# Expert weight streaming: down-projection loads of the static expert pass moved to the GpSimd DMA queue, with their own completion semaphores

A Trainium2 kernel in raw Bass, reviewed for correctness before it was run.

## The reference

~~~python
import jax, jax.numpy as jnp
from jax import lax
import numpy as np
D_MODEL = 1024
BATCH = 1
SEQ = 1024
DEPTH = 1
CHUNK = 64
Q_BLOCK = 2 * CHUNK
N_META = 16
HEAD_DIM = 64
MIX_WIDTH = D_MODEL
ATTN_WIDTH = MIX_WIDTH // 2
CONV_WIDTH = MIX_WIDTH - ATTN_WIDTH
N_ATTN_HEADS = ATTN_WIDTH // HEAD_DIM
N_MIX_GROUPS = MIX_WIDTH // HEAD_DIM
CONV_K = 3
SPLIT_SIZES = (ATTN_WIDTH, ATTN_WIDTH, ATTN_WIDTH, N_ATTN_HEADS, CONV_WIDTH, CONV_WIDTH, CONV_WIDTH)
IN_WIDTH = sum(SPLIT_SIZES)
N_GROUPS = 4
EXPERTS_PER_GROUP = 8
N_EXPERTS = N_GROUPS * EXPERTS_PER_GROUP
TOP_K = 2
D_EXPERT = D_MODEL // 2
MOE_BLOCK = 128
EPS = 1e-6
kernel_name = "hymba_fox_shortconv_hmoe_block"
def rmsnorm(x, g):
    xf = x.astype(jnp.float32)
    y = xf * lax.rsqrt(jnp.mean(xf * xf, axis=-1, keepdims=True) + EPS)
    return (y * g.astype(jnp.float32)).astype(x.dtype)
def forgetting_attention(q, k, v, f_logit):
    bsz, L, H, hd = q.shape
    Lp = -(-L // Q_BLOCK) * Q_BLOCK
    pad = Lp - L
    q = jnp.pad(q, ((0, 0), (0, pad), (0, 0), (0, 0)))
    k = jnp.pad(k, ((0, 0), (0, pad), (0, 0), (0, 0)))
    v = jnp.pad(v, ((0, 0), (0, pad), (0, 0), (0, 0)))
    log_f = jnp.pad(jax.nn.log_sigmoid(f_logit.astype(jnp.float32)), ((0, 0), (0, pad), (0, 0)))
    cum = jnp.cumsum(log_f, axis=1).transpose(0, 2, 1)
    pos = jnp.arange(Lp)
    nb = Lp // Q_BLOCK
    qb = q.reshape(bsz, nb, Q_BLOCK, H, hd).transpose(1, 0, 3, 2, 4)
    cqb = cum.reshape(bsz, H, nb, Q_BLOCK).transpose(2, 0, 1, 3)
    pb = pos.reshape(nb, Q_BLOCK)
    scale = HEAD_DIM ** -0.5
    def block(args):
        qi, ci, pi = args
        s = jnp.einsum('bhqd,bkhd->bhqk', qi, k, preferred_element_type=jnp.float32) * scale
        s = s + ci[..., None] - cum[:, :, None, :]
        s = jnp.where(pos[None, :] <= pi[:, None], s, -jnp.inf)
        p = jax.nn.softmax(s, axis=-1)
        return jnp.einsum('bhqk,bkhd->bqhd', p.astype(v.dtype), v)
    o = lax.map(block, (qb, cqb, pb))
    return o.transpose(1, 0, 2, 3, 4).reshape(bsz, Lp, H, hd)[:, :L]
def short_gated_conv(xc, b_gate, c_gate, w):
    u = c_gate * xc
    L = u.shape[1]
    up = jnp.pad(u, ((0, 0), (CONV_K - 1, 0), (0, 0)))
    z = sum(up[:, i:i + L] * w[i].astype(u.dtype) for i in range(CONV_K))
    return b_gate * z
def hierarchical_moe(h, w_rg, b_rg, w_re, b_re, w_gate, w_up, w_down):
    n_tok, d = h.shape
    g_prob = jax.nn.softmax((h @ w_rg).astype(jnp.float32) + b_rg.astype(jnp.float32), axis=-1)
    g_idx = jnp.argmax(g_prob, axis=-1)
    g_w = jnp.max(g_prob, axis=-1)
    e_logits = ((h @ w_re).astype(jnp.float32) + b_re.astype(jnp.float32)).reshape(n_tok, N_GROUPS, EXPERTS_PER_GROUP)
    e_logits = jnp.take_along_axis(e_logits, g_idx[:, None, None], axis=1)[:, 0]
    top_p, top_i = lax.top_k(jax.nn.softmax(e_logits, axis=-1), TOP_K)
    top_p = top_p / jnp.sum(top_p, axis=-1, keepdims=True)
    weights = g_w[:, None] * top_p
    expert = g_idx[:, None] * EXPERTS_PER_GROUP + top_i
    n_asg = n_tok * TOP_K
    flat_e = expert.reshape(-1)
    flat_tok = jnp.repeat(jnp.arange(n_tok), TOP_K)
    flat_w = weights.reshape(-1)
    order = jnp.argsort(flat_e)
    se, stok, sw = flat_e[order], flat_tok[order], flat_w[order]
    counts = jnp.bincount(flat_e, length=N_EXPERTS)
    starts = jnp.cumsum(counts) - counts
    padded = (counts + MOE_BLOCK - 1) // MOE_BLOCK * MOE_BLOCK
    pad_end = jnp.cumsum(padded)
    pad_start = pad_end - padded
    dest = pad_start[se] + (jnp.arange(n_asg) - starts[se])
    n_blocks = -(-n_asg // MOE_BLOCK) + N_EXPERTS
    rows = n_blocks * MOE_BLOCK
    xbuf = jnp.zeros((rows, d), h.dtype).at[dest].set(h[stok])
    blk_e = jnp.minimum(jnp.searchsorted(pad_end, jnp.arange(n_blocks) * MOE_BLOCK, side='right'), N_EXPERTS - 1)
    def expert_block(args):
        xb, e = args
        return (jax.nn.silu(xb @ w_gate[e]) * (xb @ w_up[e])) @ w_down[e]
    ybuf = lax.map(expert_block, (xbuf.reshape(n_blocks, MOE_BLOCK, d), blk_e)).reshape(rows, d)
    y = ybuf[dest] * sw[:, None].astype(h.dtype)
    return jax.ops.segment_sum(y, stok, num_segments=n_tok)
def setup_inputs(seed: int = 0) -> dict:
    key = jax.random.key(seed)
    ks = jax.random.split(key, 20)
    f32 = jnp.float32
    nrm = lambda k, shape, scale: jax.random.normal(k, shape, f32) * scale
    return {
        'x': nrm(ks[0], (BATCH, SEQ, D_MODEL), 1.0),
        'meta_tokens': nrm(ks[1], (N_META, D_MODEL), 1.0),
        'attn_norm': 1.0 + nrm(ks[2], (DEPTH, D_MODEL), 0.02),
        'w_in': nrm(ks[3], (DEPTH, D_MODEL, IN_WIDTH), D_MODEL ** -0.5),
        'b_forget': jax.random.uniform(ks[4], (DEPTH, N_ATTN_HEADS), f32, 1.0, 4.0),
        'conv_w': nrm(ks[5], (DEPTH, CONV_K, CONV_WIDTH), CONV_K ** -0.5),
        'mix_norm': 1.0 + nrm(ks[6], (DEPTH, MIX_WIDTH), 0.02),
        'w_out': nrm(ks[7], (DEPTH, MIX_WIDTH, D_MODEL), MIX_WIDTH ** -0.5),
        'ffn_norm': 1.0 + nrm(ks[8], (DEPTH, D_MODEL), 0.02),
        'w_router_group': nrm(ks[9], (DEPTH, D_MODEL, N_GROUPS), D_MODEL ** -0.5),
        'b_router_group': nrm(ks[10], (DEPTH, N_GROUPS), 0.01),
        'w_router_expert': nrm(ks[11], (DEPTH, D_MODEL, N_EXPERTS), D_MODEL ** -0.5),
        'b_router_expert': nrm(ks[12], (DEPTH, N_EXPERTS), 0.01),
        'w_gate': nrm(ks[13], (DEPTH, N_EXPERTS, D_MODEL, D_EXPERT), D_MODEL ** -0.5),
        'w_up': nrm(ks[14], (DEPTH, N_EXPERTS, D_MODEL, D_EXPERT), D_MODEL ** -0.5),
        'w_down': nrm(ks[15], (DEPTH, N_EXPERTS, D_EXPERT, D_MODEL), D_EXPERT ** -0.5),
        'final_norm': 1.0 + nrm(ks[16], (D_MODEL,), 0.02),
    }
def reference(x, meta_tokens, attn_norm, w_in, b_forget, conv_w, mix_norm, w_out, ffn_norm,
              w_router_group, b_router_group, w_router_expert, b_router_expert,
              w_gate, w_up, w_down, final_norm):
    bsz = x.shape[0]
    meta = jnp.broadcast_to(meta_tokens[None].astype(x.dtype), (bsz, N_META, D_MODEL))
    h = jnp.concatenate([meta, x], axis=1)
    L = h.shape[1]
    split_at = [int(s) for s in np.cumsum(SPLIT_SIZES)[:-1]]
    for l in range(DEPTH):
        z = rmsnorm(h, attn_norm[l])
        q, k, v, f_logit, xc, b_gate, c_gate = jnp.split(z @ w_in[l], split_at, axis=-1)
        f_logit = f_logit.astype(jnp.float32) + b_forget[l].astype(jnp.float32)
        heads = (bsz, L, N_ATTN_HEADS, HEAD_DIM)
        attn = forgetting_attention(q.reshape(heads), k.reshape(heads), v.reshape(heads), f_logit)
        attn = attn.reshape(bsz, L, ATTN_WIDTH)
        conv = short_gated_conv(xc, b_gate, c_gate, conv_w[l])
        mixed = jnp.concatenate([attn, conv.astype(attn.dtype)], axis=-1)
        mixed = rmsnorm(mixed.reshape(bsz, L, N_MIX_GROUPS, HEAD_DIM),
                        mix_norm[l].reshape(N_MIX_GROUPS, HEAD_DIM)).reshape(bsz, L, MIX_WIDTH)
        h = h + mixed @ w_out[l]
        z = rmsnorm(h, ffn_norm[l]).reshape(bsz * L, D_MODEL)
        ffn = hierarchical_moe(z, w_router_group[l], b_router_group[l], w_router_expert[l],
                               b_router_expert[l], w_gate[l], w_up[l], w_down[l])
        h = h + ffn.reshape(bsz, L, D_MODEL)
    out = rmsnorm(h, final_norm)
    return out[:, N_META:]
_drawn_inputs = setup_inputs
def setup_inputs(seed=0):
    import zlib
    import numpy as np
    out = dict(_drawn_inputs(seed))
    spreads = {}
    factors = {'ffn_norm': 3.03, 'b_router_group': 6.559, 'b_router_expert': 6.368, 'final_norm': 2.858}
    for name, (base, spread) in spreads.items():
        noise = np.random.default_rng([zlib.crc32(name.encode()), seed]).standard_normal(out[name].shape)
        drawn = base * np.exp(spread * noise) if base else spread * noise
        out[name] = __import__('jax').numpy.asarray(drawn.astype(out[name].dtype))
    for name, factor in factors.items():
        out[name] = (out[name] * factor).astype(out[name].dtype)
    return out
~~~

## The kernel before

This version passed the check below.

Parts that the change does not touch are left out, as marked.

~~~python
import concourse.bass as bass
from concourse import mybir
from contextlib import ExitStack
F32 = mybir.dt.float32
F32R = mybir.dt.float32r
BF16 = mybir.dt.bfloat16
I32 = mybir.dt.int32
ACT = mybir.ActivationFunctionType
ALU = mybir.AluOpType
AX = mybir.AxisListType
P = 128
SEQ, META, D = 1024, 16, 1024
L = SEQ + META
NT = SEQ // P
KD = D // P
HEADS, HD = 8, 64
PAIRS = HEADS // 2
AW, CW = 512, 512
Q0, K0, V0, F0, X0, B0, C0 = 0, 512, 1024, 1536, 1544, 2056, 2568
NG, EPG, NE, DE = 4, 8, 32, 512
EPS = 1e-6
NEG = -1e30
LN_AND_EXP = "natural_log_exp_and_others"
BLK = 96
OVB = 2 * SEQ // BLK // 2 * 2 + 2
NBLK = NE + OVB
UNITS, UNIT = 6, 2048
NB_LESS = SEQ // BLK
BANK = 512
CH = 348
LP = 3 * CH
CHUNKS = [(b * CH, CH) for b in range(3)]
class Chain:
    def __init__(self, eng, sem):
        self.eng, self.sem, self.base, self.n, self.off = eng, sem, 0, 0, None
    def link(self, ins):
        ins.then_inc(self.sem, 1)
        self.n += 1
        self.eng.wait_ge(self.sem, self.base + self.n if self.off is None else self.off + (self.base + self.n))
    def enter(self, i, per):
        self.base, self.n, self.off, self.per = self.base + self.n, 0, i * per, per
# ... lines 42 to 47 left out
class Core:
    def __init__(self, nc, ctx):
        self.nc, self.ctx, self.scope, self.spent = nc, ctx, ctx, []
    def sem(self, name):
        sem = self.scope.enter_context(self.nc.semaphore(name))
# ... lines 53 to 55 left out
    def sb(self, ctx, name, shape, dt):
        return ctx.enter_context(self.nc.sbuf_tensor(name, shape, dt))
    def ps(self, ctx, name, shape, dt=F32):
        return ctx.enter_context(self.nc.psum_tensor(name, shape, dt))
def constants(c, nc, begin):
# ... lines 61 to 63 left out
    with nc.Block() as block:
# ... lines 65 to 67 left out
        @block.gpsimd
        def _(pool):
            for buf, value in steps:
                nc.gpsimd.memset(buf[:], value).then_inc(made, 1)
            pool.wait_ge(made, len(steps))
            nc.gpsimd.affine_select(out=c.ident[:], in_=c.ident[:], compare_op=ALU.not_equal, fill=1.0, base=0,
                                    pattern=[[-1, P]], channel_multiplier=1)
# ... lines 75 to 90 left out
PASSES = 3 * KD
# ... lines 92 to 107 left out
def mixers(c, nc, x, meta_tokens, attn_norm, w_in, b_forget, conv_w, mix_norm):
    GR = [tile_groups(i) for i in range(NT)] * 2
    STEPS = 2 * NT
    before = [sum(len(g) for g in GR[:s]) for s in range(STEPS + 1)]
    NGR = before[-1]
    NPV = STEPS // 2
    TAPS = 3
    FT = CW // P
    assert FT == PAIRS
    WT = 6
    NEXT = WT
# ... lines 119 to 121 left out
    with ExitStack() as ctx:
# ... lines 123 to 148 left out
        F = {n: c.sem("f_" + n) for n in ("w_in", "w_hi", "w_lo", "multiplied", "y_done", "mag_done", "exp_done",
# ... lines 150 to 158 left out
        S = {n: c.sem("a_" + n) for n in names}
        raw_in = [c.sem(f"a_raw_in{s}") for s in range(2)]
        PIECES = 1 + NT
# ... lines 162 to 168 left out
        N = {n: c.sem("n_" + n) for n in ("gain_in", "squared", "logged", "rooted", "scaled", "turned", "hi", "lo", "mixg_in")}
# ... lines 170 to 173 left out
        def load_first_weights(sp, t):
            col = (Q0, K0)[t]
            sp.dma_start(raw[t][:], w_in[0, :, col:col + P].rearrange("(k p) n -> p k n", p=P)).then_inc(raw_in[t], 16)
        def begin(sp):
            load_piece(sp, 0)
# ... lines 179 to 194 left out
        OUTS = [halves, banks(s3), banks(pj), banks(pj), banks(pj), halves, halves]
        COLS = [q_cols, CHUNKS, CHUNKS, CHUNKS, CHUNKS, q_cols, q_cols]
# ... lines 197 to 201 left out
        with nc.Block() as block:
            @block.sync
            def _(sp):
                def load(i, t):
                    sp.wait_ge(S["split_lo"], i * WT + (t + 1))
                    col = (Q0, K0, V0, X0, C0, B0, Q0 + P, K0 + P)[t]
                    sp.dma_start(raw[t % 2][:], w_in[0, :, bass.ds(i * P + col, P)].rearrange("(k p) n -> p k n", p=P)
                                 ).then_inc(raw_in[t % 2], 16)
                for n in range(3, PIECES):
                    sp.wait_ge(N["scaled"], n - 2)
# ... lines 212 to 242 left out
            def _(act):
# ... lines 244 to 246 left out
                def split_high(i, t):
                    act.wait_ge(raw_in[t % 2], i * (16 * WT // 2) + 16 * (t // 2 + 1))
                    act.wait_ge(S["projected"], i * WT + (t + 1))
                    nc.scalar.activation(wh[t % 2][:], raw[t % 2][:], ACT.Copy).then_inc(S["split_hi"], 1)
                def root(n):
                    m, at = rows[n], slice(n, n + 1)
# ... lines 253 to 285 left out
                def pair(i, final):
                    def split(t):
                        split_high(i, t)
                    def projected(t):
# ... lines 290 to 372 left out
            def _(dve):
# ... lines 374 to 401 left out
                dve.wait_ge(F["w_hi"], 1)
                nc.vector.tensor_tensor(f_wl[:], f_w[:], f_wh[:].bitcast(F32), ALU.subtract).then_inc(F["w_lo"], 1)
                for n in range(PIECES):
                    if n == 1:
# ... lines 406 to 427 left out
                def pair(i, final):
                    def split(t):
                        split_low(i, t)
                    dve.wait_ge(S["q_hi"], i + 1)
                    nc.vector.scalar_tensor_tensor(out=qs[upper, 0, :], in0=pj[lower, 0:SEQ], scalar=HD ** -0.5,
                                                   in1=qs[lower, 0, :].bitcast(F32), op0=ALU.mult, op1=ALU.subtract)
                    nc.vector.scalar_tensor_tensor(out=qs[lower, 1, :], in0=pj[upper, 0:SEQ], scalar=HD ** -0.5,
                                                   in1=qs[upper, 1, :].bitcast(F32), op0=ALU.mult,
                                                   op1=ALU.subtract).then_inc(S["q_lo"], 1)
                    split(2)
                    dve.wait_ge(S["k_hi"], i + 1)
                    for h in range(2):
# ... lines 440 to 442 left out
                    last.then_inc(S["k_lo"], 1)
                    split(3)
                    dve.wait_ge(S["v_hi"], i + 1)
                    vt = s3[:, 0:SEQ].rearrange("p (t f) -> p t f", f=P)
# ... lines 447 to 453 left out
                    last.then_inc(S["v_lo"], 1)
                    split(4)
                    for s in range(STEPS + 2):
                        if s >= 2 and s <= STEPS:
                            dve.wait_ge(S["turned"], i * NGR + before[s - 1])
                            if s % 2 == 0:
                                nc.vector.tensor_copy(meta_probs[:], tp[0][:, 0:META]).then_inc(S["meta_kept"], 1)
                        if s < STEPS:
                            h, w = s // NT, width(s % NT)
                            dve.wait_ge(S["scored"], i * STEPS + (s + 1))
                            if s % NT == 0:
                                dve.wait_ge(S["cb_in"], i * 32 + (16 * h + 16))
                            if s % 2 == 0 and s >= 2:
                                dve.wait_ge(S["meta_kept"], i * NPV + s // 2)
                            dve.sem_inc(S["passed"], 1)
                            link(nc.vector.tensor_tensor_reduce(tp[s % 2][:, 0:w], s3[:, 0:w], cb[:, 0:w], 1.0, NEG,
                                                                ALU.add, ALU.max, top[:, s:s + 1]))
                            nc.vector.tensor_scalar(ntop[:, s:s + 1], top[:, s:s + 1], -1.0, None,
                                                    ALU.mult).then_inc(S["topped"], 1)
                        if s >= 3 and s % 2 == 1:
                            g = (s - 3) // 2
                            f = own_half[g // (NPV // 2)]
# ... lines 476 to 496 left out
                        if s == 6:
                            split(5)
                        if s == 9:
                            dve.wait_ge(S["x_copied"], i + 1)
# ... lines 501 to 503 left out
                        if s in (10, 11, 12):
                            t = s - 10
                            src = u[:, META - (TAPS - 1) + t:META - (TAPS - 1) + t + SEQ]
                            w = taps[:, bass.ds(i + t * FT, 1)]
                            if t == 0:
                                dve.wait_ge(S["u_done"], i + 1)
                                link(nc.vector.tensor_scalar(cv[:, 0:SEQ], src, w, None, ALU.mult))
                            else:
                                link(nc.vector.scalar_tensor_tensor(out=cv[:, 0:SEQ], in0=src, scalar=w,
                                                                    in1=cv[:, 0:SEQ], op0=ALU.mult, op1=ALU.add))
                        if s == 13 and not final:
                            split(NEXT)
                        if s == STEPS - 2:
                            dve.wait_ge(S["projected"], i * WT + 8)
                            nc.vector.tensor_tensor(cv[:, 0:SEQ], cv[:, 0:SEQ], pj[:, 0:SEQ], ALU.mult).then_inc(S["gated"], 1)
                        if s == STEPS:
# ... lines 520 to 522 left out
                            nc.vector.tensor_copy(tp[0][:, 0:SEQ].rearrange("p (t h f) -> p t h f", t=NT, h=2),
                                                  rden[:].rearrange("p (h t o) -> p t h o", h=2, o=1).to_broadcast(
                                                      [P, NT, 2, HD])).then_inc(S["rden_done"], 1)
                            if not final:
                                split(NEXT + 1)
                    def mix(value, root, col):
                        return nc.vector.scalar_tensor_tensor(
# ... lines 530 to 545 left out
            def _(pe):
# ... lines 547 to 582 left out
                for n in range(PIECES):
                    turn(n)
                    if n == 4:
                        pe.wait_ge(F["w_lo"], 1)
                        pe.wait_ge(N["lo"], 2 * 4)
                        forget(0, 0, 12)
# ... lines 589 to 600 left out
                def pair(i, final):
# ... lines 602 to 606 left out
                    def filler_parts(s):
                        if s not in filler or (final and filler[s][0] == NEXT):
                            return [None] * 3
                        t, a, b = filler[s]
                        n = len(GR[s - 1]) if 1 <= s <= STEPS else 1
                        ahead = 0 if a == 0 and s >= 1 else 1
                        cuts = [a, b, b, b] if s == 0 else [a, a + ahead, a + 3, b] if n >= 2 else [a, a + 2 * ahead, b, b]
                        return [(t, x, y) if x < y else None for x, y in zip(cuts, cuts[1:])]
                    def fill(part):
                        if part:
# ... lines 617 to 629 left out
                    for s in range(STEPS + 2):
# ... lines 631 to 638 left out
                        if s >= 1:
                            fill(parts[0])
                        if s >= 3 and s % 2 == 1:
                            g = (s - 3) // 2
                            h, ga = g // (NPV // 2), g % (NPV // 2)
# ... lines 644 to 646 left out
                            for kt in range(2 * ga + 2):
                                a = P if kt == 2 * ga + 1 else 0
                                for probs in (pth, ptl):
                                    nc.tensor.matmul(out[:, a:2 * P], v2[:, kt, h, :], probs[:, kt, a:2 * P],
                                                     start=kt == 0 and probs is pth, stop=False, skip_group_check=True)
                            nc.tensor.matmul(out, v2[:, NT, h, :], pth[:, NT, :], start=False, stop=False,
                                             skip_group_check=True)
                            nc.tensor.matmul(out, v2[:, NT, h, :], ptl[:, NT, :], start=False, stop=True,
                                             skip_group_check=True).then_inc(S["pv_done"], 1)
                        if 1 <= s <= STEPS:
                            r = s - 1
                            pe.wait_ge(S["probs"], i * STEPS + (r + 1))
                            for a, group in enumerate(GR[r]):
# ... lines 660 to 663 left out
                                for kt in group:
                                    if kt == "meta":
                                        pe.wait_ge(S["meta_kept"], i * NPV + (r + 1) // 2)
                                        for b, probs in enumerate((meta_probs[:], tp[1][:, 0:META])):
                                            mm = nc.tensor.transpose(pt[0:META, at + b * P:at + (b + 1) * P],
                                                                     probs, c.ident[:])
                                    else:
                                        mm = nc.tensor.transpose(pt[:, at:at + P],
                                                                 tp[r % 2][:, META + kt * P:META + (kt + 1) * P],
                                                                 c.ident[:])
                                    at += P
                                mm.then_inc(S["turned"], 1)
                                fill(parts[1 + a] if a < 2 else None)
                        elif s > STEPS:
                            pe.wait_ge(S["rden_done"], i + 1)
                            pe.wait_ge(S["pt_lo"], i * NGR + NGR)
                            for t in range(NT):
                                out = s3[:, 2 * BANK + t * P:2 * BANK + (t + 1) * P] if t < NT // 2 else \
                                    pt[:, (t - NT // 2) * P:(t - NT // 2 + 1) * P]
                                mm = nc.tensor.transpose(out, tp[0][:, t * P:(t + 1) * P], c.ident[:])
                            mm.then_inc(S["spread"], 1)
                            fill(parts[1])
                            fill(parts[2])
                        else:
                            fill(parts[1])
                            fill(parts[2])
# ... lines 690 to 699 left out
def output_projection(c, nc, x, w_out, ffn_norm, w_rg, b_rg, w_re, b_re):
    NR = NG + NE
    SLOTS = 4
    with ExitStack() as ctx:
        raw = [c.sb(ctx, f"o_raw{s}", [P, D], F32) for s in range(SLOTS)]
        wh = c.sb(ctx, "o_wh", [P, KD, D], F32R)
        wl = c.sb(ctx, "o_wl", [P, KD, D], F32R)
# ... lines 707 to 719 left out
        S = {n: c.sem("o_" + n) for n in ("w_hi", "w_lo", "m_hi", "m_lo", "multiplied", "h2_done", "squared", "z2_done",
                                          "turned", "t_copied", "logits", "logits_out", "blanked", "own_a", "passed")}
        raw_in = [c.sem(f"o_raw_in{s}") for s in range(SLOTS)]
        x_in = [c.sem(f"o_x_in{s}") for s in range(2)]
        stored = [c.sem(f"o_stored{s}") for s in range(2)]
# ... lines 725 to 734 left out
        ROUNDS = NT // 2
        with nc.Block() as block:
            @block.sync
            def _(sp):
                def weights(k):
                    if k >= SLOTS:
                        sp.wait_ge(S["w_lo"], k - SLOTS + 1)
                    sp.dma_start(raw[k % SLOTS][:], w_out[0, k * P:(k + 1) * P, :]).then_inc(raw_in[k % SLOTS], 16)
                for k in range(SLOTS):
                    weights(k)
# ... lines 745 to 766 left out
            @block.gpsimd
            def _(pool):
                for sem in c.spent:
                    pool.sem_clear(sem)
                nc.gpsimd.memset(blank[:], 0.0).then_inc(S["blanked"], 1)
                pool.wait_ge(S["blanked"], 1)
                for b in range(NE, NBLK):
                    pool.wait_ge(S["multiplied"], 2 + 1 + (b - NE) * (NT - 1) // OVB)
                    pool.dma_start(c.yrows[b * BLK:(b + 1) * BLK, :], blank[:]).then_inc(S["blank_out"], 16)
                pool.wait_ge(S["blank_out"], 16 * OVB)
            @block.scalar
            def _(act):
# ... lines 779 to 798 left out
                for k in range(KD):
                    act.wait_ge(raw_in[k % SLOTS], 16 * (k // SLOTS + 1))
                    nc.scalar.activation(wh[:, k, :], raw[k % SLOTS][:], ACT.Copy).then_inc(S["w_hi"], 1)
                with act.Fori(0, ROUNDS - 1) as i:
                    chain.enter(i, 4)
# ... lines 804 to 809 left out
            def _(dve):
# ... lines 811 to 830 left out
                for k in range(KD):
                    dve.wait_ge(S["w_hi"], k + 1)
                    nc.vector.tensor_tensor(wl[:, k, :], raw[k % SLOTS][:], wh[:, k, :].bitcast(F32),
                                            ALU.subtract).then_inc(S["w_lo"], 1)
                dve.wait_ge(small_in, 16 * 5)
                with dve.Fori(0, ROUNDS - 1) as i:
# ... lines 837 to 841 left out
            def _(pe):
# ... lines 843 to 874 left out
                for k in range(KD):
                    pe.wait_ge(S["w_lo"], k + 1)
                    for b in range(2):
                        mm = product(0, k, b)
# ... lines 879 to 884 left out
def route(c, nc, w_gate, w_up, w_down):
    with ExitStack() as ctx:
# ... lines 887 to 922 left out
        S = {n: c.sem("r_" + n) for n in ("made", "g_ready", "g_exp", "e_ready", "e_exp", "marked", "counted", "placed",
                                          "collected", "own")}
        tile4 = lambda ap: ap.rearrange("p t (g e) -> p t g e", e=EPG)
        with nc.Block() as block:
            @block.gpsimd
            def _(pool):
                nc.gpsimd.iota(iota_i[:], pattern=[[1, NE]], base=0, channel_multiplier=0)
                nc.gpsimd.iota(limits_i[:], pattern=[[BLK, NB_LESS]], base=BLK, channel_multiplier=0)
# ... lines 931 to 934 left out
            def _(sp):
                for e, kind, j in [(0, 0, 2), (0, 1, 3), (0, 2, 4), (0, 3, 5), (1, 0, 0), (1, 1, 1)]:
                    to, src = unit(c.raw[j], kind, e, w_gate, w_up, w_down)
                    sp.dma_start(to, src).then_inc(c.raw_in[j], 16)
            @block.scalar
            def _(act):
# ... lines 941 to 957 left out
            def _(dve):
                link = Chain(dve, S["own"]).link
                V = nc.vector
# ... lines 961 to 1029 left out
                link(V.tensor_copy(c.slot_of[:].rearrange("p (j t) -> p j t", j=2), slot[:]))
                link(V.tensor_tensor(ovcmp[:], ovend[:].rearrange("p (o e) -> p o e", o=1).to_broadcast([P, OVB, NE]),
                                     iota_e[:, 0:OVB].rearrange("p (b o) -> p b o", o=1).to_broadcast([P, OVB, NE]), ALU.is_le))
                link(V.tensor_reduce(ove_f[:], ovcmp[:], AX.X, ALU.add))
                link(V.tensor_scalar(ove_f[:], ove_f[:], float(NE - 1), None, ALU.min))
                link(V.tensor_copy(c.over_expert[:, 1:1 + OVB], ove_f[0:1, :]))
                link(V.tensor_scalar(pairs_f[:], ovend[:, NE - 1:NE], 1.0, 0.5, ALU.add, ALU.mult))
                link(V.tensor_tensor(ovcmp[:, 0, 0:OVB // 2 + 1], pairs_f[:, 0:1].to_broadcast([P, OVB // 2 + 1]),
                                     iota_e[:, 1:OVB // 2 + 2], ALU.is_ge))
                link(V.tensor_reduce(pairs_f[:], ovcmp[:, 0, 0:OVB // 2 + 1], AX.X, ALU.add))
                link(V.tensor_copy(c.over_expert[:, 1 + OVB:2 + OVB], pairs_f[0:1, :]))
                dve.wait_ge(S["collected"], 1)
                link(V.tensor_copy(lanes[:], p_lane[0:BLK, 0:NBLK + 1]))
                link(V.scalar_tensor_tensor(out=c.row_tokens[:], in0=p_tile[0:BLK, 0:NBLK + 1], scalar=float(P),
                                            in1=lanes[:], op0=ALU.mult, op1=ALU.add))
def unit(raw, j, e, w_gate, w_up, w_down):
    n, w = (DE, (w_gate, w_up)[j // 2]) if j < 4 else (D, w_down)
    half = UNIT // n
    rows = w[0, bass.ds(e, 1), :, :].rearrange("o (p k) n -> p (o k) n", p=P)
    return raw[:].rearrange("p (k n) -> p k n", n=n), rows[:, (j % 2) * half:(j % 2 + 1) * half, :]
def experts(c, nc, tag, pairs, block0, w_gate, w_up, w_down):
    dynamic = pairs is None
    RING = 4
    raw = c.raw
    with ExitStack() as ctx:
        wh = [c.sb(ctx, f"{tag}_wh{s}", [P, UNIT], F32R) for s in range(RING)]
        wl = [c.sb(ctx, f"{tag}_wl{s}", [P, UNIT], F32R) for s in range(RING)]
        xg = [c.sb(ctx, f"{tag}_xg{s}", [BLK, D], F32) for s in range(2)]
        xh = [c.sb(ctx, f"{tag}_xh{s}", [P, KD * BLK], F32R) for s in range(2)]
        xl = [c.sb(ctx, f"{tag}_xl{s}", [P, KD * BLK], F32R) for s in range(2)]
        ids = [c.sb(ctx, f"{tag}_ids{s}", [BLK, 1], I32) for s in range(2)]
        act_g = c.sb(ctx, tag + "_act_g", [BLK, DE], F32)
        hid = c.sb(ctx, tag + "_hid", [BLK, DE], F32)
        hh = c.sb(ctx, tag + "_hh", [P, DE // P * BLK], F32R)
        hl = c.sb(ctx, tag + "_hl", [P, DE // P * BLK], F32R)
        ys = [c.sb(ctx, f"{tag}_ys{s}", [BLK, D], F32) for s in range(2)]
        pg = c.ps(ctx, tag + "_pg", [BLK, BANK])
        pu = c.ps(ctx, tag + "_pu", [BLK, BANK])
        px = c.ps(ctx, tag + "_px", [P, D])
        phid = c.ps(ctx, tag + "_phid", [P, BANK])
        py = c.ps(ctx, tag + "_py", [BLK, D])
        S = {n: c.sem(f"{tag}_{n}") for n in ("w_hi", "w_lo", "unit_used", "x_turned", "x_hi", "x_lo",
                                              "silu_done", "h_done", "h_turned", "h_hi", "h_lo",
                                              "y_copied", "ids_ready", "passed")}
        raw_in = [c.sem(f"{tag}_raw_in{j}") for j in range(UNITS)] if dynamic else c.raw_in
        gathered = [c.sem(f"{tag}_gathered{s}") for s in range(2)]
        stored = [c.sem(f"{tag}_stored{s}") for s in range(2)]
        def tiles4(ap):
            return ap.rearrange("p (b n) -> p b n", n=4 * BLK)
        def banks4(ap):
            return ap.rearrange("p (b n) -> p b n", n=BANK)[:, :, 0:4 * BLK]
        FIRST, INNER, CLOSING = (2, 0, -4)
        GATE, UP, DOWN = (0, 1), (2, 3), (4, 5)
        def kinds(shift):
            return {FIRST: GATE + UP, INNER: GATE + UP + DOWN, CLOSING: DOWN}[shift]
        def rounds(eng, step):
            def prologue():
                step(0, 0, 0, FIRST)
                step(0, 1, 1, INNER)
            def inner(i):
                for u in range(2):
                    step(i, u, i * 2 + u, INNER)
            count = c.over_expert[0:1, 1 + OVB:2 + OVB]
            if not dynamic:
                c.more[eng] = eng.value_load(count, min_val=0, max_val=OVB // 2)
                prologue()
                with eng.Fori(1, pairs) as i:
                    inner(i)
                step(pairs, 0, pairs * 2, CLOSING)
                return
            n = c.more[eng]
            with eng.If(n > 0):
                prologue()
                with eng.If(n > 1):
                    with eng.Fori(1, n) as i:
                        inner(i)
                with eng.Else():
                    eng.nop()
                step(n, 0, n * 2, CLOSING)
            with eng.Else():
                eng.nop()
        def split(N, j):
            return N * UNITS + (UNITS + j + 1)
        def used(N, kind, shift=INNER):
            return N * UNITS + (RING + kind + shift + 1)
        def shift_of(N):
            return FIRST if isinstance(N, int) and N == 0 else INNER
        with nc.Block() as block:
            @block.sync
            def _(sp):
                def step(i, u, N, shift):
                    if dynamic:
                        e, behind = (None if drop else sp.value_load(c.over_expert[0:1, bass.ds(at, 1)], min_val=0, max_val=NE - 1)
                                     for at, drop in ((N + 1, shift == CLOSING), (N, shift == FIRST)))
                    else:
                        e, behind = N, N - 1
                    for kind in kinds(shift):
                        j = kind + shift
                        if not dynamic and (shift == FIRST or (isinstance(N, int) and N == 1 and j < 2)):
                            continue
                        if not (shift == FIRST or (isinstance(N, int) and N == 1 and j < 2)):
                            sp.wait_ge(S["w_lo"], split(N, j - UNITS))
                        to, src = unit(raw[j], kind, behind if kind in DOWN else e, w_gate, w_up, w_down)
                        sp.dma_start(to, src).then_inc(raw_in[j], 16)
                rounds(sp, step)
            @block.gpsimd
            def _(pool):
                def gather(slot, column, n):
                    nc.gpsimd.tensor_copy(ids[slot][:], c.row_tokens[:, column]).then_inc(S["ids_ready"], 1)
                    wait_apart(pool, S["ids_ready"], n, S["passed"])
                    nc.gpsimd.indirect_dma_start(out=xg[slot][:], out_offset=None, in_=c.z2rows[:, :],
                                                 in_offset=bass.IndirectOffsetOnAxis(ap=ids[slot][:, 0:1], axis=0)
                                                 ).then_inc(gathered[slot], 16)
                def step(i, u, N, shift):
                    if shift == FIRST:
                        gather(0, slice(block0, block0 + 1), 1)
                    if shift == CLOSING:
                        pool.wait_ge(gathered[0], i * 16 + 16)
                        return
                    pool.wait_ge(S["x_turned"], N + 1)
                    gather(1 - u, bass.ds(N + (block0 + 1), 1), N + 2)
                rounds(pool, step)
            @block.scalar
            def _(act):
                def high(N, u, j):
                    s = (UNITS * u + j) % RING
                    act.wait_ge(raw_in[j], N * 16 + (16 if j >= 2 else 0))
                    act.wait_ge(S["unit_used"], N * UNITS + (j + 1))
                    nc.scalar.activation(wh[s][:], raw[j][:], ACT.Copy).then_inc(S["w_hi"], 1)
                def x_high(N, u):
                    act.wait_ge(S["x_turned"], N + 2)
                    nc.scalar.activation(tiles4(xh[u][:]), banks4(px[:]), ACT.Copy).then_inc(S["x_hi"], 1)
                def y_out(i, u, k, down):
                    act.wait_ge(S["unit_used"], down)
                    act.wait_ge(stored[u], i * 16 + 16)
                    nc.scalar.activation(ys[u][:], py[:], ACT.Copy).then_inc(S["y_copied"], 1)
                    act.wait_ge(S["y_copied"], k + 2)
                    act.dma_start(c.yrows[bass.ds(k * BLK + block0 * BLK, BLK), :], ys[u][:]).then_inc(stored[u], 16)
                def step(i, u, N, shift):
                    if shift != CLOSING:
                        for kind in GATE:
                            high(N, u, kind + shift)
                        x_high(N, u)
                        for kind in UP:
                            high(N, u, kind + shift)
                    if shift == CLOSING:
                        for kind in DOWN:
                            high(N, u, kind + shift)
                    if not (isinstance(N, int) and N < 2):
                        y_out(i - 1, u, N - 2, used(N - 1, DOWN[1]))
                    if shift == INNER:
                        for kind in DOWN:
                            high(N, u, kind + shift)
                    if shift != CLOSING:
                        act.wait_ge(S["unit_used"], used(N, GATE[1], shift))
                        act.wait_ge(S["h_done"], N + 1)
                        nc.scalar.activation(act_g[:], pg[:], ACT.Silu).then_inc(S["silu_done"], 1)
                    if shift != FIRST:
                        act.wait_ge(S["h_turned"], N + 1)
                        if not (isinstance(N, int) and N == 1):
                            act.wait_ge(S["unit_used"], used(N - 1, DOWN[1]))
                        nc.scalar.activation(hh[:], phid[:, 0:DE // P * BLK], ACT.Copy).then_inc(S["h_hi"], 1)
                    if shift == CLOSING:
                        y_out(i - 1, 1, N - 1, used(N, DOWN[1], shift))
                        for u in range(2):
                            wait_apart(act, stored[u], i * 16 + 16, S["passed"])
                act.sem_inc(S["w_hi"], 2)
                rounds(act, step)
            @block.vector
            def _(dve):
                dve.sem_inc(S["w_lo"], UNITS + 2)
                dve.sem_inc(S["x_lo"], 1)
                dve.sem_inc(S["h_done"], 1)
                dve.sem_inc(S["h_lo"], 1)
                for u in range(2):
                    dve.sem_inc(stored[u], 16)
                dve.sem_inc(S["y_copied"], 1)
                def low(N, u, j):
                    s = (UNITS * u + j) % RING
                    dve.wait_ge(S["w_hi"], N * UNITS + (j + 1))
                    nc.vector.tensor_tensor(wl[s][:], raw[j][:], wh[s][:].bitcast(F32), ALU.subtract).then_inc(S["w_lo"], 1)
                def x_low(N, u):
                    dve.wait_ge(S["x_hi"], N + 1)
                    nc.vector.tensor_tensor(tiles4(xl[u][:]), banks4(px[:]), tiles4(xh[u][:]).bitcast(F32),
                                            ALU.subtract).then_inc(S["x_lo"], 1)
                def hidden(k):
                    dve.wait_ge(S["silu_done"], k + 2)
                    dve.wait_ge(S["unit_used"], used(k, UP[1], shift_of(k)))
                    dve.wait_ge(S["h_turned"], k + 1)
                    nc.vector.tensor_tensor(hid[:].rearrange("q (k p) -> q p k", p=P),
                                            act_g[:].rearrange("q (p k) -> q p k", p=P),
                                            pu[:].rearrange("q (p k) -> q p k", p=P), ALU.mult).then_inc(S["h_done"], 1)
                def step(i, u, N, shift):
                    if shift != CLOSING:
                        for kind in GATE:
                            low(N, u, kind + shift)
                    if shift != FIRST:
                        hidden(N - 1)
                    if shift != CLOSING:
                        x_low(N, u)
                        for kind in UP:
                            low(N, u, kind + shift)
                    if shift != FIRST:
                        for kind in DOWN:
                            low(N, u, kind + shift)
                        dve.wait_ge(S["h_hi"], N)
# ... lines 1236 to 1238 left out
            def _(pe):
# ... lines 1240 to 1250 left out
                def into_hidden(N, u, out, both, shift):
                    for kind in both:
                        s = (UNITS * u + kind + shift) % RING
                        pe.wait_ge(S["w_lo"], split(N, kind + shift))
                        for b in range(4):
                            k = (kind % 2) * 4 + b
# ... lines 1257 to 1260 left out
                def step(i, u, N, shift):
                    if shift == FIRST:
                        turn_x(0, 0, 16)
                    if shift != CLOSING:
                        pe.wait_ge(S["x_lo"], N + 2)
                        pe.wait_ge(S["silu_done"], N + 1)
                        into_hidden(N, u, pg, GATE, shift)
                    if shift != FIRST:
                        pe.wait_ge(S["h_done"], N + 1)
                        pe.wait_ge(S["h_lo"], N)
# ... lines 1271 to 1274 left out
                    if shift != CLOSING:
                        into_hidden(N, u, pu, UP, shift)
                        turn_x(N + 1, 1 - u, i * 16 + 16 * (u + 1))
                    if shift != FIRST:
                        pe.wait_ge(S["h_lo"], N + 1)
                        pe.wait_ge(S["y_copied"], N)
                        for kind in DOWN:
                            s = (UNITS * u + kind + shift) % RING
                            pe.wait_ge(S["w_lo"], split(N, kind + shift))
                            for b in range(2):
                                k = (kind - 4) * 2 + b
# ... lines 1286 to 1291 left out
def combine(c, nc, final_norm, out):
    RES = 4
    with ExitStack() as ctx:
# ... lines 1295 to 1298 left out
        S = {n: c.sem("e_" + n) for n in ("gain_in", "added", "summed", "squared", "logged", "rooted", "done")}
# ... lines 1300 to 1302 left out
        with nc.Block() as block:
            @block.gpsimd
            def _(pool):
                for t in range(NT):
                    for j in range(2):
# ... lines 1308 to 1333 left out
            def _(dve):
# ... lines 1335 to 1339 left out
                for t in range(NT):
                    for j, rest in ((0, c.mx[:, :, t * P:(t + 1) * P]), (1, flat(y[t][0][:]))):
# ... lines 1342 to 1344 left out
                        nc.vector.scalar_tensor_tensor(out=flat(y[t][0][:]), in0=flat(y[t][j][:]),
                                                       scalar=c.weight[:, j * NT + t:j * NT + t + 1], in1=rest,
                                                       op0=ALU.mult, op1=ALU.add).then_inc(S["added" if j == 0 else "summed"], 1)
                    if t >= 1:
                        finish(t - 1)
                finish(NT - 1)
def program(nc, x, meta_tokens, attn_norm, w_in, b_forget, conv_w, mix_norm, w_out, ffn_norm, w_router_group,
            b_router_group, w_router_expert, b_router_expert, w_gate, w_up, w_down, final_norm, out):
    with ExitStack() as ctx:
        c = Core(nc, ctx)
# ... lines 1355 to 1363 left out
        c.negcum = nc.dram_tensor("negcum", [HEADS, L], F32, kind="Internal").ap()
# ... lines 1365 to 1369 left out
        c.z2rows = nc.dram_tensor("z2rows", [SEQ, D], F32, kind="Internal").ap()
        c.yrows = nc.dram_tensor("yrows", [NBLK * BLK, D], F32, kind="Internal").ap()
        with ExitStack() as early:
# ... lines 1373 to 1378 left out
            output_projection(c, nc, x, w_out, ffn_norm, w_router_group, b_router_group, w_router_expert, b_router_expert)
        c.raw = [c.sb(ctx, f"raw{j}", [P, UNIT], F32) for j in range(UNITS)]
        c.raw_in = [c.sem(f"first_raw_in{j}") for j in range(UNITS)]
        route(c, nc, w_gate, w_up, w_down)
        c.more = {}
        experts(c, nc, "m", NE // 2, 0, w_gate, w_up, w_down)
        experts(c, nc, "x", None, NE, w_gate, w_up, w_down)
        combine(c, nc, final_norm, out)
_INS = ["x", "meta_tokens", "attn_norm", "w_in", "b_forget", "conv_w", "mix_norm", "w_out", "ffn_norm", "w_router_group",
        "b_router_group", "w_router_expert", "b_router_expert", "w_gate", "w_up", "w_down", "final_norm"]
def kernel(**inputs):
    import numpy as _np
# ... lines 1391 to 1395 left out
    for name in _INS:
        a = _np.ascontiguousarray(inputs[name])
        arrays[f"in_{name}_dram"] = a
        args.append(nc.dram_tensor(f"in_{name}_dram", a.shape, _mybir.dt.from_np(a.dtype), kind="ExternalInput").ap())
    out = nc.dram_tensor("out_0_dram", (1, SEQ, D), F32, kind="ExternalOutput").ap()
# ... lines 1401 to 1404 left out
~~~

## The change

In the static pass over the 32 experts, the sync engine issued every weight load. The change leaves the gate and up loads there and has GpSimd issue the two down-projection units of each step, next to the token gather it already issues. These units signal a new semaphore pair, `down_in`, and the scalar engine waits on it before splitting them. The dynamic overflow pass keeps its old path.

~~~diff
--- before.py
+++ after.py
@@ -1071,8 +1071,9 @@
         S = {n: c.sem(f"{tag}_{n}") for n in ("w_hi", "w_lo", "unit_used", "x_turned", "x_hi", "x_lo",
                                               "silu_done", "h_done", "h_turned", "h_hi", "h_lo",
                                               "y_copied", "ids_ready", "passed")}
         raw_in = [c.sem(f"{tag}_raw_in{j}") for j in range(UNITS)] if dynamic else c.raw_in
+        down_in = [c.sem(f"{tag}_down_in{s}") for s in range(2)]
         gathered = [c.sem(f"{tag}_gathered{s}") for s in range(2)]
         stored = [c.sem(f"{tag}_stored{s}") for s in range(2)]
         def tiles4(ap):
             return ap.rearrange("p (b n) -> p b n", n=4 * BLK)
@@ -1124,8 +1125,10 @@
                     else:
                         e, behind = N, N - 1
                     for kind in kinds(shift):
                         j = kind + shift
+                        if not dynamic and kind in DOWN:
+                            continue
                         if not dynamic and (shift == FIRST or (isinstance(N, int) and N == 1 and j < 2)):
                             continue
                         if not (shift == FIRST or (isinstance(N, int) and N == 1 and j < 2)):
                             sp.wait_ge(S["w_lo"], split(N, j - UNITS))
@@ -1142,19 +1145,28 @@
                                                  ).then_inc(gathered[slot], 16)
                 def step(i, u, N, shift):
                     if shift == FIRST:
                         gather(0, slice(block0, block0 + 1), 1)
+                    if not dynamic and shift != FIRST:
+                        for kind in DOWN:
+                            j = kind + shift
+                            pool.wait_ge(S["w_lo"], split(N, j - UNITS))
+                            to, src = unit(raw[j], kind, N - 1, w_gate, w_up, w_down)
+                            pool.dma_start(to, src).then_inc(down_in[kind - 4], 16)
                     if shift == CLOSING:
                         pool.wait_ge(gathered[0], i * 16 + 16)
                         return
                     pool.wait_ge(S["x_turned"], N + 1)
                     gather(1 - u, bass.ds(N + (block0 + 1), 1), N + 2)
                 rounds(pool, step)
             @block.scalar
             def _(act):
-                def high(N, u, j):
+                def high(N, u, j, shift):
                     s = (UNITS * u + j) % RING
-                    act.wait_ge(raw_in[j], N * 16 + (16 if j >= 2 else 0))
+                    if not dynamic and shift != FIRST and j - shift in DOWN:
+                        act.wait_ge(down_in[j - shift - 4], N * 16)
+                    else:
+                        act.wait_ge(raw_in[j], N * 16 + (16 if j >= 2 else 0))
                     act.wait_ge(S["unit_used"], N * UNITS + (j + 1))
                     nc.scalar.activation(wh[s][:], raw[j][:], ACT.Copy).then_inc(S["w_hi"], 1)
                 def x_high(N, u):
                     act.wait_ge(S["x_turned"], N + 2)
@@ -1167,20 +1179,20 @@
                     act.dma_start(c.yrows[bass.ds(k * BLK + block0 * BLK, BLK), :], ys[u][:]).then_inc(stored[u], 16)
                 def step(i, u, N, shift):
                     if shift != CLOSING:
                         for kind in GATE:
-                            high(N, u, kind + shift)
+                            high(N, u, kind + shift, shift)
                         x_high(N, u)
                         for kind in UP:
-                            high(N, u, kind + shift)
+                            high(N, u, kind + shift, shift)
                     if shift == CLOSING:
                         for kind in DOWN:
-                            high(N, u, kind + shift)
+                            high(N, u, kind + shift, shift)
                     if not (isinstance(N, int) and N < 2):
                         y_out(i - 1, u, N - 2, used(N - 1, DOWN[1]))
                     if shift == INNER:
                         for kind in DOWN:
-                            high(N, u, kind + shift)
+                            high(N, u, kind + shift, shift)
                     if shift != CLOSING:
                         act.wait_ge(S["unit_used"], used(N, GATE[1], shift))
                         act.wait_ge(S["h_done"], N + 1)
                         nc.scalar.activation(act_g[:], pg[:], ACT.Silu).then_inc(S["silu_done"], 1)
~~~

## The check

The check is the build for the chip, then a run in the instruction-level simulator with its race detector on. The run must end, and the outputs must be finite and agree with the reference within bounds. The ways it can end:

A. it passes
B. a data race: two accesses to the same memory (SBUF, PSUM or DRAM) that nothing orders, a PSUM bank conflict among them
C. a semaphore race: a wait that different increments can meet, or an increment or clear that is not ordered with a wait and can change what the wait sees
D. deadlock or hang: instructions wait on each other for ever, whether the build finds the cycle, the simulator stops, or the run times out
E. NaN or inf turns up in an output or on the way
F. wrong values: finite, but they differ from the reference by more than the check allows
G. a read of memory that was never written or still holds another tile's data, or an access out of bounds
H. the build refuses the kernel: no space, an operand or instruction that the hardware rules do not allow, or a check of the builder such as low-precision accumulation
I. the chip stops the program with an error

## The review, before the run

**Unit numbering.** Step 0 uses slots j=2..5. Steps 1..31 use j=0..5, with down in 4 and 5. Closing step 32 uses j=0,1 for the last expert's down. `w_lo` starts at 8, so after the low split of (N, j) it stands at 8 + 6N + j − 1 = 6N + j + 7, which is `split(N, j)`.

**raw[4], raw[5], and raw[0], raw[1] at closing (the riskiest reuse).** The writer is now the Pool DMA; the readers are `high` on ACT and `low` on DVE.
- Pool waits `pool.wait_ge(S["w_lo"], split(N, j - UNITS))`, meaning the low split of (N−1, j) is done.
- That split waited on `w_hi`, so the ACT read is also done.
- ACT had waited for the earlier DMA, so write-after-write is ordered too.
- N=1, j=4: the wait is 11, and w_lo is 8+3 after (0,2), (0,3), (0,4). Correct.
- Closing, j=0: the wait is 193 = 8+185, reached exactly after (31,0). The last sync load of raw[0], at step 31, was consumed by that split.

**down_in counts.** There is one increment of 16 per slot per step N=1..32. ACT waits `down_in[j - shift - 4] >= N * 16`: 16 at N=1 and 512 at N=32. The index is j−4 for INNER and j for CLOSING, which matches Pool's `down_in[kind - 4]`. The next increment is issued only after the `w_lo` that follows ACT's wait, so two loads on one semaphore never overlap.

**raw_in counts.** Slots 4 and 5 get only the routing phase's load, and only step 0 waits on them (16). Slots 2 and 3 stand at 16(N+1). Slots 0 and 1 stand at 16N through N=31. Closing no longer waits on raw_in. The sync skip and the ACT branch select the same units.

**Deadlock through Pool's in-order stream (least trusted).** The gather for N+1 now sits behind the waits for low(N−1,4) and low(N−1,5).
- Those splits need the down loads that Pool issued in step N−1 before its gather, slots freed by the gate matmuls of step N−1, and `y_out(N-3)`, which needs the down matmuls of step N−2.
- `x_high(N-1)` needs `turn_x(N-1)`, which PE issues in step N−2.
- PE first needs the gather for N+1 at `turn_x(N + 1, ...)`, late in step N. None of the above depends on that point, so there is no cycle; the gather is only issued later.
- At startup, step 0 gathers tokens 0 and 1 before any down wait. low(0,5) needs only the routing loads and x0.

**xg and ids reuse.** The `x_turned >= N+1` wait still precedes each gather for N+1, unchanged. The closing `gathered[0]` wait is 272 = 17 gathers × 16.

**Addresses and legality.** Pool's source expert is `N - 1`, as `behind` was on sync; the range is 0..31. Each unit is 128 partitions with 8 KiB contiguous per partition, fp32 to fp32 with no cast, so few descriptors. A register-held offset on a plain Pool DMA is new in the visible code. The Trainium skill's "DMA: Bandwidth & Descriptors" lists plain DMAs among GpSimd's uses and names no rule against it. Each DMA has one wait in front, as on sync.

**Semaphore supply.** Four more are allocated, two of them unused in the dynamic pass. Mixer semaphores appear to belong to the earlier scope, cleared through `c.spent`. The visible tail comes to roughly a hundred against the 256 on the core, of which some are reserved, though the omitted lines prevent an exact count.

**Dynamic pass.** Every new branch is guarded by `not dynamic`. Its first loads into the shared `raw` come after the static block ends, and ACT has consumed every Pool load by then.

**Numerics.** The bytes, splits and matmul order are the same. No bounds or uninitialised reads change.

A 88%, B 2%, C 2%, D 3%, E 0.5%, F 1%, G 0.5%, H 2.5%, I 0.5%

Forecast: A.

## The result

The version failed with a semaphore race.

~~~text
SemaphoreRace: Activation (I-4857) waits for semaphore $223 m_down_in0 >= 496, which can be met by Pool (I-4649) (incremented it to 496) and also by Pool (I-4674) (incremented it to 512): on hardware the wait may pass after either.
~~~

## The repair

A later version passed the same check. Against the failing version:

~~~diff
--- before.py
+++ after.py
@@ -1067,18 +1067,19 @@
         pu = c.ps(ctx, tag + "_pu", [BLK, BANK])
         px = c.ps(ctx, tag + "_px", [P, D])
         phid = c.ps(ctx, tag + "_phid", [P, BANK])
         py = c.ps(ctx, tag + "_py", [BLK, D])
         S = {n: c.sem(f"{tag}_{n}") for n in ("w_hi", "w_lo", "unit_used", "x_turned", "x_hi", "x_lo",
                                               "silu_done", "h_done", "h_turned", "h_hi", "h_lo",
                                               "y_copied", "ids_ready", "passed")}
         raw_in = [c.sem(f"{tag}_raw_in{j}") for j in range(UNITS)] if dynamic else c.raw_in
         down_in = [c.sem(f"{tag}_down_in{s}") for s in range(2)]
+        last_in = [c.sem(f"{tag}_last_in{s}") for s in range(2)]
         gathered = [c.sem(f"{tag}_gathered{s}") for s in range(2)]
         stored = [c.sem(f"{tag}_stored{s}") for s in range(2)]
         def tiles4(ap):
             return ap.rearrange("p (b n) -> p b n", n=4 * BLK)
         def banks4(ap):
             return ap.rearrange("p (b n) -> p b n", n=BANK)[:, :, 0:4 * BLK]
         FIRST, INNER, CLOSING = (2, 0, -4)
         GATE, UP, DOWN = (0, 1), (2, 3), (4, 5)
         def kinds(shift):
@@ -1145,30 +1146,32 @@
                                                  ).then_inc(gathered[slot], 16)
                 def step(i, u, N, shift):
                     if shift == FIRST:
                         gather(0, slice(block0, block0 + 1), 1)
                     if not dynamic and shift != FIRST:
                         for kind in DOWN:
                             j = kind + shift
                             pool.wait_ge(S["w_lo"], split(N, j - UNITS))
                             to, src = unit(raw[j], kind, N - 1, w_gate, w_up, w_down)
-                            pool.dma_start(to, src).then_inc(down_in[kind - 4], 16)
+                            pool.dma_start(to, src).then_inc(last_in[kind - 4] if shift == CLOSING else down_in[kind - 4], 16)
                     if shift == CLOSING:
                         pool.wait_ge(gathered[0], i * 16 + 16)
                         return
                     pool.wait_ge(S["x_turned"], N + 1)
                     gather(1 - u, bass.ds(N + (block0 + 1), 1), N + 2)
                 rounds(pool, step)
             @block.scalar
             def _(act):
                 def high(N, u, j, shift):
                     s = (UNITS * u + j) % RING
-                    if not dynamic and shift != FIRST and j - shift in DOWN:
+                    if not dynamic and shift == CLOSING:
+                        act.wait_ge(last_in[j - shift - 4], 16)
+                    elif not dynamic and shift == INNER and j in DOWN:
                         act.wait_ge(down_in[j - shift - 4], N * 16)
                     else:
                         act.wait_ge(raw_in[j], N * 16 + (16 if j >= 2 else 0))
                     act.wait_ge(S["unit_used"], N * UNITS + (j + 1))
                     nc.scalar.activation(wh[s][:], raw[j][:], ACT.Copy).then_inc(S["w_hi"], 1)
                 def x_high(N, u):
                     act.wait_ge(S["x_turned"], N + 2)
                     nc.scalar.activation(tiles4(xh[u][:]), banks4(px[:]), ACT.Copy).then_inc(S["x_hi"], 1)
                 def y_out(i, u, k, down):
~~~

## Which parts matter

Each of these was run through the same check:

- only the part of the repair at lines 1076 to 1076 (from `gathered = [c.sem(f"{tag}_gathered{s}") for s in range(2)]`) of the failing version: failed with a semaphore race, as before
- the repair without its part at lines 1154 to 1154 (from `pool.dma_start(to, src).then_inc(down_in[kind - 4], 16)`) of the failing version: failed with a semaphore race, as before
- the repair without its part at lines 1165 to 1165 (from `if not dynamic and shift != FIRST and j - shift in DOWN:`) of the failing version: deadlocked ("DeadlockException: Deadlock detected! / simulate(): machine quiescent with 8 timeline(s) still parked — deadlock: /   core 0 I-4874: parked on SemWait { wait: SyncWait { sync_type: semaphore, id: 223, ant_name: Some("m_down_in0"), wait_mode: sem_ge_imm, wait_value: Some(512), wait_reg: None }, receive_overhead_ns: 4 }")

## Why

**The fault.** In the static pass, `down_in` is indexed by kind, but Pool's guard before each load is indexed by raw slot:

- `pool.wait_ge(S["w_lo"], split(N, j - UNITS))`
- `pool.dma_start(to, src).then_inc(down_in[kind - 4], 16)`

For INNER steps the two agree. Kind 4 is always slot 4, so the guard for the next load on `down_in[0]` is the low split of the previous unit loaded on `down_in[0]`. That split comes after ACT's wait for the unit. With `low(N, j)` leaving `w_lo` at 6N + j + 7, the load of step N+1 waits for 6N + 11, which is exactly the low split of (N, 4).

At CLOSING, shift is −4, so kind 4 goes to slot 0. The guard becomes `split(32, -6)` = 193, which is the low split of (31, 0). It protects raw[0] correctly. The semaphore is still `down_in[0]`, however, and its previous user is unit (31, 4), whose low split leaves `w_lo` at 197. Nothing holds the closing load back from 193 to 197.

**How the message arises.** Steps N=1..31 each add 16, so the load of step 31 takes `down_in0` to 31·16 = 496. The closing load takes it to 512.

ACT's wait for 496 is `act.wait_ge(down_in[j - shift - 4], N * 16)` at N=31. In ACT's step 31 that wait comes after `high` of units 0 and 1, `x_high`, `high` of units 2 and 3, and `y_out`. Once ACT and DVE have split (31, 0), Pool may issue the closing load while ACT has yet to reach the 496 wait. Pool's other waits in between, on `x_turned` and on the gather's ids, do not require ACT to have passed it either.

Nor does Pool wait for its own step-31 load to land. Both increments can therefore meet the wait, which is what the tool names. The same arithmetic puts `down_in[1]` in the same position: the guard is 194 where 198 would be needed. The message shows only `m_down_in0`.

**The repair.** The closing loads get semaphores of their own:

- Pool signals `last_in[kind - 4] if shift == CLOSING else down_in[kind - 4]`.
- ACT waits `act.wait_ge(last_in[j - shift - 4], 16)` at closing.

Now `down_in` carries only INNER loads, each ordered behind the previous wait, and each `last_in` carries one load and one wait. This cures the fault: no two loads share a semaphore while in flight, and the closing load may still overlap step 31.

The runs of parts show that the pieces belong together:

- The declaration of `last_in` alone leaves the race.
- Without the change to Pool's increment the race remains, because the closing load still raises `down_in0` to 512.
- Without the change to ACT's branch the run deadlocks. Pool's closing load, earlier in the flow of data, now increments `last_in`. ACT's later closing wait still asks `down_in0` for 512, and it stops at 496. This is an increment that never comes, not a cycle.

The rewritten condition `elif not dynamic and shift == INNER and j in DOWN` selects the same INNER units as before; only the closing branch is new.

A closing guard of 197 and 198 in place of 193 and 194 would also order the increments, at the price of a later load (not run). What the evidence does not settle is how often the two loads overlap in time.

## On a chip

It can do harm on a chip. The Trainium skill's "DMA: Bandwidth & Descriptors" says that each DMA's engines finish independently, and that early completions of a later DMA on the same semaphore can fill the count before the earlier one has fully landed, with stale partitions observed on trn2. Here ACT could split parts of raw[4] that still hold the previous expert's down weights; no run above shows such an outcome.

## The review in hindsight

The step that went wrong is under "down_in counts": "The next increment is issued only after the `w_lo` that follows ACT's wait, so two loads on one semaphore never overlap." That holds for INNER steps, but it was stated for CLOSING too without setting the closing guard's number against ACT's previous wait.

The review had the number one paragraph earlier: "Closing, j=0: the wait is 193 = 8+185, reached exactly after (31,0)." It used 193 to clear reuse of raw[0] and never set it against the previous user of the semaphore, unit (31, 4), whose split leaves 197. It also noted that "The index is j−4 for INNER and j for CLOSING", which is the very point where slot and semaphore part company.

All of this was in the printed code. `FIRST, INNER, CLOSING = (2, 0, -4)` moves the slot, `kind - 4` does not move the semaphore, and ACT's `step` puts the INNER down units after the gate and up units. The old code indexed `raw_in[j]` by slot, so guard and semaphore moved together.

The deadlock trace, named as least trusted, was sound, but attention was spent there while the semaphore race got 2%.

## What to carry to other kernels

When loads that each have their own wait move to a new completion semaphore, check two things separately for every load: that its buffer is free, and that its issuer is held back until the previous load on the same semaphore has landed or the wait for it has already passed. A guard that proves the first need not prove the second when buffer and semaphore are indexed differently. Put numbers on the peeled first and last steps, where a shifted slot can break an agreement that holds in the loop. Where the two differ, give the odd load its own semaphore and change the increment and the wait together.
